# A change to a kernel

A Trainium2 kernel in raw Bass. Each change is traced through the code before it is run; then its result is given, and at the end why.

## The inputs

From the reference program:

~~~python
D_MODEL = 1024
BATCH = 1
SEQ = 512
DEPTH = 2
N_MIXERS = 2
N_NSA_LAYERS = (DEPTH + 1) // 2
N_RG_LAYERS = DEPTH // 2
EPS = 1e-6
NSA_HEADS = 16
NSA_GROUPS = 4
NSA_HPG = NSA_HEADS // NSA_GROUPS
HEAD_DIM = 64
CMP_STRIDE = 16
CMP_BLOCK = 2 * CMP_STRIDE
CMP_HIDDEN = 256
SEL_BLOCK = 64
SEL_TOP_N = 8
WINDOW = 512
Q_BLOCK = 128
N_BRANCH = 3
Q_DIM = NSA_HEADS * HEAD_DIM
KV_DIM = NSA_GROUPS * HEAD_DIM
NSA_IN = Q_DIM + 6 * KV_DIM + N_BRANCH * NSA_HEADS
RNN_WIDTH = 1408
RNN_BLOCKS = 16
RNN_BLOCK_W = RNN_WIDTH // RNN_BLOCKS
CONV_WIDTH = 4
RG_C = 8.0
FFN_HIDDEN = ((8 * D_MODEL // 3 + 255) // 256) * 256
N_ATTN_LAYERS = (DEPTH + 1) // 2
N_RWKV_LAYERS = DEPTH // 2
DA_HEADS = 8
DA_HEAD_DIM = D_MODEL // (2 * DA_HEADS)
DA_QBLOCK = 128
RMS_EPS = 1e-5
RW_HEAD = 64
RW_HEADS = D_MODEL // RW_HEAD
RW_DECAY_LORA = max(32, int(round(1.8 * D_MODEL ** 0.5 / 32)) * 32)
RW_AAA_LORA = max(32, int(round(1.8 * D_MODEL ** 0.5 / 32)) * 32)
RW_GN_EPS = 64e-5
def setup_inputs(seed=0):
    out = dict(first_inputs(seed))
    for name, value in second_inputs(seed + 1).items():
        if name != "x":
            out[name + "_2"] = value
    return out
def setup_inputs(seed=0):
    import zlib
    import numpy as np
    out = dict(_drawn_inputs(seed))
    spreads = {}
    factors = {'nsa_cmp_pos': 3.14,
     'nsa_q_gain': 5.862,
     'nsa_k_gain': 5.378,
     'rg_b_a': 8.0,
     'rg_b_x': 8.0,
     'attn_subln_g_2': 6.655,
     'rw_w1_2': 8.0,
     'rw_w2_2': 8.0,
     'rw_a0_2': 5.053,
     'rw_k_k_2': 7.627,
     'rw_k_a_2': 5.778,
     'rw_lnx_g_2': 21.73,
     'rw_lnx_b_2': 25.229,
     'moe_rg_b_2': 4.776,
     'moe_re_b_2': 6.945}
    for name, (base, spread) in spreads.items():
        noise = np.random.default_rng([zlib.crc32(name.encode()), seed]).standard_normal(out[name].shape)
        drawn = base * np.exp(spread * noise) if base else spread * noise
        out[name] = __import__('jax').numpy.asarray(drawn.astype(out[name].dtype))
    for name, factor in factors.items():
        out[name] = (out[name] * factor).astype(out[name].dtype)
    return out
~~~

## The kernel

This version passes the check below. Parts that the changes do not touch are left out, as marked.

~~~python
import math
from contextlib import ExitStack
import concourse.bass as bass
from concourse import mybir
F32 = mybir.dt.float32
F32R = mybir.dt.float32r
BF16 = mybir.dt.bfloat16
I32 = mybir.dt.int32
U32 = mybir.dt.uint32
P = 128
SEQ = 512
D = 1024
KD = D // P
TC = SEQ // P
# ... lines 15 to 28 left out
        self.eng, self.sem, self.n, self.base = eng, sem, 0, None
    def link(self, ins):
        self.n += 1
        ins.then_inc(self.sem, 1)
        self.eng.wait_ge(self.sem, self.n if self.base is None else self.base + self.n)
        return ins
# ... lines 35 to 62 left out
class EarlyWeights:
    def __init__(self, B, name, st, kt, cols, loads, tile=None, head=0, second=False, side="left"):
        self.B, self.head = B, head
# ... lines 66 to 69 left out
        if second:
            self.second = st.enter_context(B.nc.sbuf_tensor(name + "_w1", [P, kt, cols], F32))
# ... lines 72 to 89 left out
def dense(B, name, n, tiles, kt, kp, width, loads, x, act_body=None, dve_body=None, unrolled=False, xhi=None, xlo=None, is_split=False, pool_body=None, dve_head=None, norm=None, early=None, sp_tail=None, slots=None, coming=None):
# ... lines 91 to 101 left out
        ps = st.enter_context(nc.psum_tensor(name + "_ps", [P, 2 * tiles, SEQ], F32))
# ... lines 103 to 112 left out
        ahead = early is not None and early.second is not None
# ... lines 114 to 262 left out
        last = B.nc.tensor.matmul(out[c * 32:(c + 1) * 32, 0:P], B.ones_d[:, 0:32], src[:, c * P:(c + 1) * P], start=(k == 0), stop=(k == KD - 1))
# ... lines 264 to 266 left out
        last = B.nc.tensor.matmul(out[:, c * P:(c + 1) * P], B.ident[:, 32 * c:32 * c + 1].broadcast_to([P, P]), rows, start=True, stop=True)
    return last
class RmsModulate:
    def __init__(self, B, name, st, gain, layer, part, scaled, rstd, summed_early=False):
        nc = B.nc
        self.summed_early = summed_early
        self.B, self.gain, self.layer, self.part, self.t, self.rstd = B, gain, layer, part, scaled, rstd
        self.coef = st.enter_context(nc.sbuf_tensor(name + "_coef", [P, KD], F32))
        self.ps = st.enter_context(nc.psum_tensor(name + "_ps", [P, SEQ], F32))
        self.act_squared, self.dve_squared = B.sem(name + "_act_squared"), B.sem(name + "_dve_squared")
        self.summed, self.rooted, self.coef_ready, self.inverted, self.spreaded, self.scaled = (B.sem(f"{name}_{s}") for s in (
            "summed", "rooted", "coef_ready", "inverted", "spreaded", "scaled"))
# ... lines 279 to 281 left out
        B = self.B
# ... lines 283 to 285 left out
        B = self.B
# ... lines 287 to 289 left out
        B = self.B
# ... lines 291 to 301 left out
        B = self.B
# ... lines 303 to 305 left out
        B = self.B
# ... lines 307 to 309 left out
        B, ALU = self.B, self.B.ALU
        B.nc.vector.scalar_tensor_tensor(out=self.coef[:], in0=B.modT[:, self.layer, self.part + 1], scalar=1.0,
                                         in1=B.cols(self.gain, self.layer * KD, KD), op0=ALU.add, op1=ALU.mult).then_inc(self.coef_ready, 1)
# ... lines 313 to 319 left out
        B, ALU = self.B, self.B.ALU
        B.nc.vector.scalar_tensor_tensor(out=self.t[:, k], in0=B.xT[:, k], scalar=self.coef[:, k:k + 1], in1=self.ps[:],
                                         op0=ALU.mult, op1=ALU.mult).then_inc(self.scaled, 1)
    def remainder(self, k, xlo, xhi):
        B, ALU = self.B, self.B.ALU
        return B.nc.vector.scalar_tensor_tensor(out=xlo, in0=self.t[:, k], scalar=B.modT[:, self.layer, self.part, k:k + 1],
                                                in1=xhi.bitcast(F32), op0=ALU.add, op1=ALU.subtract)
# ... lines 327 to 330 left out
        ps = st.enter_context(nc.psum_tensor("c_ps", [P, 7, 512], F32))
# ... lines 332 to 338 left out
        psM, psR = ps[:, 6], ps[:, 0]
        x_loaded, v_first, v_loaded = B.sem("x_loaded"), B.sem("v_first"), B.sem("v_loaded")
        B.cmp_mask = st.enter_context(nc.sbuf_tensor("c_cmp_mask", [P, TC, 32], F32))
        B.router_loaded = nc.alloc_semaphore("router_loaded")
        B.ahead_loaded = [nc.alloc_semaphore(f"ahead_loaded{u}") for u in range(AHEAD)]
        B.y_dram = nc.dram_tensor("expert_rows", (ROOM * BLK, D), F32, kind="Internal").ap()
        pool_chain, turned, taken, masks_zero = B.sem("c_pool_chain"), B.sem("c_turned"), B.sem("c_taken"), B.sem("c_masks_zero")
        block = st.enter_context(nc.Block())
        B.vec = {}
# ... lines 348 to 469 left out
def add_mixed(B, layer, part, tiles=2):
# ... lines 471 to 477 left out
def ffn(B, layer, next_weights=None):
# ... lines 479 to 482 left out
    with ExitStack() as st:
# ... lines 484 to 493 left out
        with ExitStack() as s2:
# ... lines 495 to 497 left out
            gated = s2.enter_context(nc.sbuf_tensor(f"ffn{layer}_silu", [P, 2, SEQ], F32))
# ... lines 499 to 519 left out
def nsa(B):
# ... lines 521 to 532 left out
    with ExitStack() as st:
# ... lines 534 to 548 left out
        sel = x_scope.enter_context(nc.sbuf_tensor("cp_sel", [P, 2, 2, HD], F32))
# ... lines 550 to 562 left out
        with ExitStack() as s2:
# ... lines 564 to 585 left out
            psH = s2.enter_context(nc.psum_tensor("cp_psH", [P, 2, 2, P], F32))
            psR = (psH[:, 0], psT[:, 0:2 * P].rearrange("p (o c) -> p o c", c=P))
            psO = s2.enter_context(nc.psum_tensor("cp_psO", [P, SEQ], F32))
            psG = psS[:, 0:TC * 64].rearrange("p (c n) -> p c n", n=64)
            psV = psO[:, 0:4 * HD].rearrange("p (g d) -> p g d", d=HD)
# ... lines 591 to 600 left out
            spread, scaled, heads_ready, r_hi = (B.sem("cp_" + s) for s in ("spread", "scaled", "heads_ready", "r_hi"))
# ... lines 602 to 720 left out
            def _(dve):
# ... lines 722 to 736 left out
                def scale(u):
# ... lines 738 to 784 left out
def nsa_attention(B, projT, kz, kcz, vnat, vcz, gates, ohi, olo, early):
    nc, A, ACT, ALU = B.nc, B.A, B.ACT, B.ALU
    X = mybir.AxisListType.X
    UNITS = [(it, i, b) for it in range(8) for i in range(TC) for b in range(2)]
# ... lines 789 to 792 left out
    KEEP = 3
    with ExitStack() as st:
        sb = lambda name, shape, dt=F32: st.enter_context(nc.sbuf_tensor("na_" + name, shape, dt))
# ... lines 796 to 806 left out
        psT = st.enter_context(nc.psum_tensor("na_psT", [P, 2, SEQ], F32))
        psO = st.enter_context(nc.psum_tensor("na_psO", [P, SEQ], F32))
        psC = st.enter_context(nc.psum_tensor("na_psC", [P, SEQ], F32))
        scored, maxed, exped, inverted, normed, turned = (B.sem("na_" + s) for s in ("scored", "maxed", "exped", "inverted", "normed", "turned"))
# ... lines 811 to 983 left out
        def _(act):
            def exps(v):
# ... lines 986 to 989 left out
                for h in range(2):
                    nc.scalar.activation(prob[:, v % KEEP, h, 0:(i + 1) * P], psS[:, v % 2, h, 0:(i + 1) * P], ACT.Exp,
                                         bias=negm[:, v % 2, h:h + 1], accum_out=sums[:, v % KEEP, h:h + 1]).then_inc(exped, 1)
# ... lines 993 to 1100 left out
            def link(k, ins):
                ins.then_inc(conv_chain, 1)
                dve.wait_ge(conv_chain, i * 4 + (k + 2))
# ... lines 1104 to 1312 left out
ALPHA = (2 * 2) ** 0.25
# ... lines 1314 to 1330 left out
GROUPS, EPG = 4, 8
EXPERTS = GROUPS * EPG
HID = D // 2
BLK = 32
MAXB = EXPERTS + 2 * SEQ // BLK
ROOM = MAXB + 4
UNITS = 10
PARTS = 3
AHEAD = 2
# ... lines 1340 to 1343 left out
def diff_attention(B, early_in, right):
# ... lines 1345 to 1348 left out
    N = KD * TC
    LAST = TC - 1
    with ExitStack() as st:
# ... lines 1352 to 1355 left out
        with ExitStack() as s2:
# ... lines 1357 to 1363 left out
            KEEP = 3
# ... lines 1365 to 1370 left out
            psT = s2.enter_context(nc.psum_tensor("da_psT", [P, 2, SEQ], F32))
            psO = s2.enter_context(nc.psum_tensor("da_psO", [P, TC, P], F32))
            psV = s2.enter_context(nc.psum_tensor("da_psV", [P, TC, P], F32))
            scored, maxed, exped, combined, turned, taken, valued, o_taken, squared, v_turned, v_taken = (B.sem("da_" + x) for x in (
                "scored", "maxed", "exped", "combined", "turned", "taken", "valued", "o_taken", "squared", "v_turned", "v_taken"))
            summed, varied, rooted, scaled, o_turned, hi_taken, lo_taken, lam_prod, lam_summed, lam_exp, chain_sem = (B.sem("da_" + x) for x in (
# ... lines 1377 to 1380 left out
            gain = B.cols("attn_subln_g_2", 0, 1)
# ... lines 1382 to 1385 left out
            def _(sp):
# ... lines 1387 to 1389 left out
                sp.dma_start(spare, zero[:].unsqueeze(1).broadcast_to([P, (ROOM - EXPERTS) * BLK // P, D])).then_inc(cleared, 16)
                sp.wait_ge(cleared, 16)
            @block.tensor
            def _(pe):
# ... lines 1394 to 1430 left out
                def turn_out(n):
                    pe.wait_ge(scaled, n + 1)
# ... lines 1433 to 1441 left out
                nc.tensor.matmul(psV[:, 0, 0:2], B.ones[0:HD, :], t[0:HD, 0:2], start=True, stop=True).then_inc(lam_summed, 1)
# ... lines 1443 to 1462 left out
            def _(act):
                def exps(v):
# ... lines 1465 to 1467 left out
                    for c in range(2):
                        nc.scalar.activation(prob[:, v % KEEP, c, 0:keys(v)], psS[:, v % 2, c, 0:keys(v)], ACT.Exp,
                                             bias=negm[:, v % 2, c:c + 1], accum_out=sums[:, c, v:v + 1]).then_inc(exped, 1)
                def take_values(n):
# ... lines 1472 to 1474 left out
                    nc.scalar.activation(vnat[:, n % 2], psV[:], ACT.Copy).then_inc(v_taken, 1)
# ... lines 1476 to 1480 left out
                def copy(u):
# ... lines 1482 to 1484 left out
                    nc.scalar.activation(diffT[:, u % 2, 0:keys(u)], psT[:, u % 2, 0:keys(u)], ACT.Copy).then_inc(taken, 1)
                def root(m):
                    act.wait_ge(varied, m + 1)
                    part = slice(TC * PARTS[m][0], TC * (PARTS[m][-1] + 1))
                    nc.scalar.activation(ssq[:, part], ssq[:, part], ACT.Sqrt, scale=1.0 / P, bias=B.eps_ln[:, 0:1]).then_inc(rooted, 1)
                def take_out(n):
                    act.wait_ge(o_turned, n + 1)
                    nc.scalar.activation(ohi[:, n], psV[:].rearrange("p i q -> p (i q)"), ACT.Copy, scale=gain).then_inc(hi_taken, 1)
                act.wait_ge(lam_summed, 1)
                nc.scalar.activation(t[:, 2:4], psV[:, 0, 0:2], ACT.Exp).then_inc(lam_exp, 1)
# ... lines 1495 to 1520 left out
            def _(dve):
# ... lines 1522 to 1551 left out
                def scale(n):
                    f = lead[:, TC * n:TC * (n + 1)].unsqueeze(2).broadcast_to([P, TC, P])
                    nc.vector.tensor_tensor(onat[:, n], onat[:, n], f, ALU.mult).then_inc(scaled, 1)
# ... lines 1555 to 1598 left out
        B.ahead = [units[:, u] for u in range(AHEAD)]
        dense(B, "da_out", KD // 2, 2, KD, P, P,
              out_loads, None, dve_body=add_deepnorm(B), xhi=ohi, xlo=olo, is_split=True, early=early, sp_tail=lambda sp: ask_gate_and_up(B, sp, 0, B.ahead))
def norm_moe(B, layer, gain, bias, mixer=None):
    nc, A, ACT, ALU = B.nc, B.A, B.ACT, B.ALU
    N = f"moe{layer}_"
    X = mybir.AxisListType.X
    y_dram = B.y_dram
    KH = HID // P
    with ExitStack() as st:
        sb = lambda s, name, shape, dt=F32: s.enter_context(nc.sbuf_tensor(N + name, shape, dt))
# ... lines 1610 to 1613 left out
        with ExitStack() as s2:
            ring = sb(s2, "ring", [P, UNITS - AHEAD, KH, D])
            room = ring[:, UNITS - AHEAD - 1]
            unit = lambda u: B.ahead[u % UNITS] if u % UNITS < AHEAD else ring[:, u % UNITS - AHEAD]
            L = sb(s2, "L", [P, TC, GROUPS + EXPERTS])
            iota = sb(s2, "iota", [P, P], I32)
            iof = sb(s2, "iof", [P, P])
            ids = sb(s2, "ids", [P, TC], I32)
            idsf = sb(s2, "idsf", [P, TC])
            before = sb(s2, "before", [P, P])
            g4 = sb(s2, "g4", [P, 3, TC, GROUPS])
            g1 = sb(s2, "g1", [P, 10, TC])
            sel = sb(s2, "sel", [P, TC, GROUPS, EPG])
            e8 = sb(s2, "e8", [P, 5, TC, EPG])
            pick = sb(s2, "pick", [P, 3, TC, GROUPS, EPG])
            e32 = sb(s2, "e32", [P, 4, EXPERTS])
            blocks = sb(s2, "blocks", [P, EXPERTS], I32)
            ahead = sb(s2, "ahead", [P, TC, EXPERTS])
            where = sb(s2, "where", [P, TC, EXPERTS])
            destf = sb(s2, "destf", [P, 2 * TC])
            cur = sb(s2, "cur", [P, BLK])
            hot2, hot = sb(s2, "hot2", [P, 2, TC, BLK]), sb(s2, "hot", [P, TC, BLK])
            scratch = sb(s2, "scratch", [P, KD * BLK + 3 * P])
            xbT = scratch[:, 0:KD * BLK].rearrange("p (k t) -> p k t", t=BLK)
            hT = scratch[:, KD * BLK:KD * BLK + P]
# ... lines 1639 to 1656 stand in the diff
            loaded = B.ahead_loaded + [B.sem(f"{N}loaded{u}") for u in range(AHEAD, UNITS)]
            loaded_by = lambda u: 16 * (u // UNITS + 1 + (layer * len(range(u % UNITS, PARTS * EXPERTS, UNITS)) if u % UNITS < AHEAD else 0))
            keyed, rank_summed, placed, begin_summed, order_ready, plan_summed = (B.sem(N + s) for s in (
                "keyed", "rank_summed", "placed", "begin_summed", "order_ready", "plan_summed"))
# ... lines 1661 to 1666 left out
            key, higher, keyT, blocksT = (sel[:].rearrange("p c g e -> p (c g e)")[:, 32 * i:32 * i + 32] for i in range(4))
            turn, turnT, later, over = (L[:].rearrange("p c n -> p (c n)")[:, 32 * i:32 * i + 32] for i in range(4))
            psRank, psBegin, psPlan = ps[:, 3, 128:160], ps[:, 3, 160:192], ps[0:1, 3, 192:256]
# ... lines 1670 to 1686 left out
            def _(sp):
# ... lines 1688 to 1699 left out
                sp.wait_ge(normed, KD)
# ... lines 1701 to 1711 left out
            def _(pool):
                chain = Chain(pool, pool_chain)
                nc.gpsimd.iota(ids[:], pattern=[[P, TC]], base=0, channel_multiplier=1)
                chain.link(nc.gpsimd.iota(iota[:], pattern=[[1, P]], base=0, channel_multiplier=0))
# ... lines 1716 to 1721 stand in the diff
                    last = sum_by_chunk(B, psM, B.xT[:, k], k)
# ... lines 1723 to 1769 stand in the diff
                            last = nc.tensor.matmul(psX[j * BLK:(j + 1) * BLK].rearrange("p (q n) -> p q n", q=2), hot[:, c],
                                                    rows_of(c)[:, j::4], start=(c == 0), stop=(c == TC - 1))
                    last.then_inc(x_gathered, 1)
                def expert_block(b, e):
# ... lines 1774 to 1786 left out
                    pe.wait_ge(hot_ready, b + 2)
# ... lines 1788 to 1791 left out
                    for k in range(KH):
                        for j in range(4):
                            last = nc.tensor.matmul(psY[j * BLK:(j + 1) * BLK], hT[:, k * BLK:(k + 1) * BLK], unit(PARTS * e + 2)[:, k, j * 256:(j + 1) * 256],
                                                    start=(k == 0), stop=(k == KH - 1))
                    last.then_inc(down_done, 1)
# ... lines 1797 to 1802 stand in the diff
                    end = end_of(pe, e)
                    with pe.Fori(begin, end) as b:
                        expert_block(b, e)
                pe.wait_ge(down_done, end_of(pe, EXPERTS - 1))
# ... lines 1807 to 1810 left out
            def _(act):
                act.wait_ge(summed, 1)
                nc.scalar.activation(mean, psM[:, 0:P], ACT.Copy).then_inc(mean_taken, 1)
                for k in range(KD):
                    act.wait_ge(centred, k + 1)
                    if k >= 2:
                        act.wait_ge(varied, k - 1)
# ... lines 1818 to 1832 stand in the diff
                act.wait_ge(g_shifted, 1)
                nc.scalar.activation(g4[:, 1], g4[:, 0], ACT.Exp).then_inc(g_exped, 1)
                act.wait_ge(e_shifted, 1)
                nc.scalar.activation(g1[:, 6], g1[:, 5], ACT.Exp).then_inc(e_exped, 1)
                def gate_and_store(b, s, j):
# ... lines 1838 to 1844 left out
                    for q in range(4):
                        rows = y_dram[:, q * 256:(q + 1) * 256].rearrange("(b t) n -> t b n", t=BLK)[:, bass.ds(b, 1)].rearrange("t o n -> t (o n)")
                        act.dma_start(rows, y[q * BLK:(q + 1) * BLK, s]).then_inc(y_stored[s], 16)
# ... lines 1848 to 1853 left out
            def _(dve):
# ... lines 1855 to 1857 left out
                wide = lambda ap, n: ap.unsqueeze(2).broadcast_to([P, TC, n])
                dve.wait_ge(averaged, 1)
                for k in range(KD):
                    V.tensor_tensor(B.xT[:, k], B.xT[:, k], psM, ALU.subtract).then_inc(centred, 1)
# ... lines 1862 to 1879 stand in the diff
                    link(V.tensor_tensor(cand, value, wide(top, n), ALU.is_equal))
                    link(V.scalar_tensor_tensor(out=cand, in0=cand, scalar=-64.0, in1=index, op0=ALU.mult, op1=ALU.add))
                    link(V.tensor_reduce(low, cand, X, ALU.min))
                    link(V.tensor_tensor(hot, cand, wide(low, n), ALU.is_equal))
                index4 = iof[:, 0:GROUPS].unsqueeze(1).broadcast_to([P, TC, GROUPS])
                index8 = iof[:, 0:EPG].unsqueeze(1).broadcast_to([P, TC, EPG])
                first_max(lg, index4, g1[:, 0], g1[:, 1], g4[:, 2], g4[:, 2], GROUPS)
                V.tensor_tensor(g4[:, 0], lg, wide(g1[:, 0], GROUPS), ALU.subtract).then_inc(g_shifted, 1)
# ... lines 1888 to 1890 left out
                first_max(e8[:, 0], index8, g1[:, 2], g1[:, 3], e8[:, 1], e8[:, 2], EPG)
                link(V.scalar_tensor_tensor(out=e8[:, 3], in0=e8[:, 2], scalar=NEG, in1=e8[:, 0], op0=ALU.mult, op1=ALU.add))
                first_max(e8[:, 3], index8, g1[:, 4], g1[:, 3], e8[:, 1], e8[:, 4], EPG)
                V.tensor_tensor(g1[:, 5], g1[:, 4], g1[:, 2], ALU.subtract).then_inc(e_shifted, 1)
                for k in range(2):
# ... lines 1896 to 1901 stand in the diff
                    link(V.tensor_tensor(ahead[:, c + 1] if c < TC - 1 else e32[:, 0], ahead[:, c], psC[:, c], ALU.add))
                link(V.tensor_scalar(blocks[:], e32[:, 0], float(BLK - 1), None, ALU.add))
                link(V.tensor_scalar(blocks[:], blocks[:], 5, None, ALU.logical_shift_right))
                link(V.tensor_scalar(e32[:, 1], blocks[:], 1.0, None, ALU.max))
                head, some = slice(0, EXPERTS), slice(FIXED, EXPERTS)
                V.memset(key[:, 0:FIXED], -1.0e6)
                link(V.scalar_tensor_tensor(out=key[:, some], in0=e32[:, 1, some], scalar=64.0, in1=iof[:, some], op0=ALU.mult, op1=ALU.subtract))
# ... lines 1909 to 1915 stand in the diff
                assert math.gcd(free, stride) == 1 and all(stride * r // free == stride * r * (65536 // free + 1) >> 16 for r in range(free))
                link(V.tensor_scalar(blocks[:], psRank, float(stride * (65536 // free + 1)), None, ALU.mult))
                link(V.tensor_scalar(blocks[:], blocks[:], 16, None, ALU.logical_shift_right))
                link(V.tensor_scalar(over[:], blocks[:], -float(free), None, ALU.mult))
                link(V.scalar_tensor_tensor(out=turn[:, some], in0=psRank[:, some], scalar=float(stride), in1=over[:, some], op0=ALU.mult, op1=ALU.add))
# ... lines 1921 to 1926 left out
                link(V.scalar_tensor_tensor(out=where[:], in0=begin, scalar=float(BLK), in1=ahead[:], op0=ALU.mult, op1=ALU.add))
                flat = lambda k: pick[:, k].rearrange("p c g e -> p c (g e)")
                for k in range(2):
                    last = V.tensor_tensor(flat(k), flat(k), where[:], ALU.mult)
                link(last)
                for k in range(2):
# ... lines 1933 to 1945 stand in the diff
                V.tensor_copy(plan[:], psPlan).then_inc(plan_ready, 1)
                def turn_x(n):
                    dve.wait_ge(x_gathered, n + 1)
                    V.transpose(scratch[:, 0:KD * BLK], psX).then_inc(x_ready, 1)
                turn_x(0)
                make_hot(1)
# ... lines 1952 to 1975 left out
def combine_and_store(B, N, y_dram, dest, gate):
    nc, ACT, ALU = B.nc, B.ACT, B.ALU
    with ExitStack() as st:
        sb = lambda name, shape: st.enter_context(nc.sbuf_tensor(N + "e_" + name, shape, F32))
        yg, sq, done = sb("yg", [P, 2, TC, D]), sb("sq", [P, D]), sb("done", [P, TC, D])
        gain, bias = sb("gain", [P, D]), sb("bias", [P, D])
        scaled_ident, gate_diag = sb("scaled_ident", [P, P]), sb("gate_diag", [P, TC, P])
        total, less, spare, root, rstd = (sb(x, [P, TC]) for x in ("total", "less", "spare", "root", "rstd"))
        ps = st.enter_context(nc.psum_tensor(N + "e_ps", [P, TC, D], F32))
        got = [[B.sem(f"{N}e_got{k}{c}") for c in range(TC)] for k in range(2)]
        rows_loaded, ident_ready, diag_ready, weighed, summed, centre_ready, squared, rooted, inverted, gained, scaled, biased, x_ordered, finished, stored = (
            B.sem(N + "e_" + x) for x in ("rows_loaded", "ident_ready", "diag_ready", "weighed", "summed", "centre_ready", "squared", "rooted", "inverted", "gained", "scaled", "biased", "x_ordered", "finished", "stored"))
# ... lines 1988 to 1990 left out
        def _(pool):
# ... lines 1992 to 1995 left out
            for c in range(TC - 1):
                pool.wait_ge(scaled, c + 1)
                nc.gpsimd.tensor_tensor(done[:, c], done[:, c], bias[:], ALU.add).then_inc(biased, 1)
        @block.sync
        def _(sp):
            for T, name in ((gain, "ln2_g_2"), (bias, "ln2_b_2")):
                sp.dma_start(T[:], B.A[name][1:2, :].broadcast_to([P, D])).then_inc(rows_loaded, 16)
# ... lines 2003 to 2030 left out
        def _(act):
# ... lines 2032 to 2034 left out
            for c in range(TC):
# ... lines 2036 to 2038 left out
                nc.scalar.activation(sq[:], yg[:, 1, c], ACT.Square, bias=one(less, c), accum_out=one(spare, c)).then_inc(squared, 1)
                act.wait_ge(squared, c + 1)
                nc.scalar.activation(one(root, c), one(spare, c), ACT.Sqrt, scale=1.0 / D, bias=B.eps_ln[:, 0:1]).then_inc(rooted, 1)
                if c < TC - 1:
                    act.wait_ge(inverted, c + 1)
                    act.wait_ge(gained, c + 1)
                    nc.scalar.activation(done[:, c], done[:, c], ACT.Copy, scale=one(rstd, c)).then_inc(scaled, 1)
        @block.vector
        def _(dve):
            nc.vector.tensor_scalar(scaled_ident[:], B.ident[:], ALPHA, None, ALU.mult).then_inc(ident_ready, 1)
            for c in range(TC):
                nc.vector.tensor_scalar(gate_diag[:, c], B.ident[:], one(gate[:, 0], c), None, ALU.mult).then_inc(diag_ready, 1)
# ... lines 2051 to 2057 left out
            def gained_rows(c):
                dve.wait_ge(centre_ready, c + 1)
                nc.vector.scalar_tensor_tensor(out=done[:, c], in0=yg[:, 1, c], scalar=one(less, c), in1=gain[:], op0=ALU.add, op1=ALU.mult).then_inc(gained, 1)
            def finish(c, parts):
                dve.wait_ge(rooted, c + 1)
                nc.vector.reciprocal(one(rstd, c), one(root, c)).then_inc(inverted, 1)
# ... lines 2064 to 2068 left out
                for h in range(parts):
                    cols = slice(h * n, (h + 1) * n)
                    nc.vector.scalar_tensor_tensor(out=done[:, c, cols], in0=done[:, c, cols], scalar=one(rstd, c), in1=bias[:, cols], op0=ALU.mult, op1=ALU.add).then_inc(finished, 1)
# ... lines 2072 to 2079 left out
NCH = SEQ // CH
DECAY = math.exp(-0.5)
def rwkv_operands(B, dest, gate, AR, K, Bt, Vn, bonus, scale, l_dram, xt_dram, x_dram):
    nc, A, ACT, ALU = B.nc, B.A, B.ACT, B.ALU
    At, R, S = AR[:, 0], AR[:, 1], AR[:, 1]
# ... lines 2085 to 2090 left out
    with ExitStack() as st:
        sb = lambda s, name, shape, dt=F32: s.enter_context(nc.sbuf_tensor("ro_" + name, shape, dt))
# ... lines 2093 to 2110 left out
        V = sb(st, "V", [P, 2, SEQ])
# ... lines 2112 to 2114 left out
        ps = st.enter_context(nc.psum_tensor("ro_ps", [P, 8, SEQ], F32))
        proj, psO, psB, psV = ps[:, 0:2], ps[:, 2:4], ps[:, 2:4], ps[:, 6:8].rearrange("p q (c d) -> p q c d", d=HD)
# ... lines 2117 to 2139 left out
        total, less, spare, root, rstd, shift = (sb(st, "ln_" + x, [P, TC]) for x in ("total", "less", "spare", "root", "rstd", "shift"))
        got = [[B.sem(f"ro_ln_got{k}{c}") for c in range(TC)] for k in range(2)]
        x_taken, weighed, joined, centre_ready, row_squared, row_rooted, row_inverted, shift_ready, scaled, scaled_rest, turned, normed = (
# ... lines 2143 to 2296 left out
        def _(act):
# ... lines 2298 to 2342 left out
            for c in range(TC):
                nc.scalar.activation(xrow[:, c].rearrange("p (b i k) -> p b i k", b=KD, k=4), B.xT[:, :, at(c)].rearrange("p b (k i) -> p b i k", k=4), ACT.Copy,
                                     scale=ALPHA).then_inc(x_taken, 1)
# ... lines 2346 to 2565 left out
def rwkv(B, dest, gate, AR):
    nc, A, ACT, ALU = B.nc, B.A, B.ACT, B.ALU
    w_o = A["rw_w_o_2"][0].rearrange("(k p) n -> p k n", p=P)
    with ExitStack() as st:
        sb = lambda s, name, shape, dt=F32: s.enter_context(nc.sbuf_tensor("rw_" + name, shape, dt))
        pb = lambda s, name, shape: s.enter_context(nc.psum_tensor("rw_" + name, shape, F32))
        K = sb(st, "K", [P, KD, SEQ])
        Bt = sb(st, "B", [P, KD, SEQ])
# ... lines 2574 to 2577 left out
        scale = sb(st, "scale", [P, KD, NCH])
# ... lines 2579 to 2593 left out
        B.ahead = [AR[:, u].rearrange("p (k a) n -> p k (a n)", a=2) for u in range(AHEAD)]
# ... lines 2595 to 2597 left out
def rwkv_result(B, AR, K, Vn, bonus, mixed_g, g_w1, ohi, olo, early):
# ... lines 2599 to 2603 left out
    with ExitStack() as st:
        sb = lambda name, shape: st.enter_context(nc.sbuf_tensor("rwy_" + name, shape, F32))
        sums, rstd, gain = sb("sums", [P, 2, KD, NCH]), sb("rstd", [P, KD, NCH]), sb("gain", [P, KD, HD])
        sq = sb("sq", [P, 2, NCH, HD])
        w2, hid = sb("w2", [RP, 2, D]), sb("hid", [RP, 2, SEQ])
        ps = st.enter_context(nc.psum_tensor("rwy_ps", [P, 4, SEQ], F32))
        psO = st.enter_context(nc.psum_tensor("rwy_psO", [P, 2, SEQ], F32))
        psH = st.enter_context(nc.psum_tensor("rwy_psH", [RP, 2, SEQ], F32))
        sem = lambda name: B.sem("rwy_" + name)
        w2_loaded, gain_loaded, hidden, activated, produced, gate_taken = sem("w2_loaded"), sem("gain_loaded"), sem("hidden"), sem("activated"), sem("produced"), sem("gate_taken")
        summed, centred, squared, varied, rooted, chain_sem = sem("summed"), sem("centred"), sem("squared"), sem("varied"), sem("rooted"), sem("chain")
        valued, gained, scaled, added, turned, gated, hi_done = sem("valued"), sem("gained"), sem("scaled"), sem("added"), sem("turned"), sem("gated"), sem("hi_done")
# ... lines 2616 to 2730 left out
def inverses(B, dve, Ls, XTs, Xs, tmp, solve_sem, loaded, solved):
# ... lines 2732 to 2761 left out
    L, X = square(Ls), square(XTs)
# ... lines 2763 to 2802 left out
def wkv(B, AR, K, Bt, Vn, scale, l_dram, xt_dram, x_dram, bonus, mixed_g, tmp, g_w1):
    nc, ACT, ALU = B.nc, B.ACT, B.ALU
    A, R = 0, 1
    PQ, N = 4, 2 * NCH
# ... lines 2807 to 2811 left out
    with ExitStack() as st:
        sb = lambda name, shape: st.enter_context(nc.sbuf_tensor("wkv_" + name, shape, F32))
# ... lines 2814 to 2823 left out
        ps = st.enter_context(nc.psum_tensor("wkv_ps", [P, 8, SEQ], F32))
        sem = lambda name: B.sem("wkv_" + name)
# ... lines 2826 to 2887 left out
        def _(pe):
# ... lines 2889 to 2940 left out
            def ahead(n, part):
# ... lines 2942 to 3051 left out
    B = Build()
    B.nc, B.A, B.out = nc, A, out
    B.ACT, B.ALU = mybir.ActivationFunctionType, mybir.AluOpType
    held = []
    def sem(name):
        held.append(nc.alloc_semaphore(name))
        return held[-1]
    B.sem = sem
# ... lines 3060 to 3063 left out
    B.recycle = recycle
# ... lines 3065 to 3079 left out
    B.upper_copies = ("nsa_q_gain", "nsa_k_gain")
    B.vector_rows = [t0, t1, t2, t3, [flat("ada_b")]]
    def cols(name, start=0, n=None):
        name = {"q_gain": "nsa_q_gain", "k_gain": "nsa_k_gain"}.get(name, name)
        tile, at, count = B.vec[name]
        n = count if n is None else n
        return B.vecT[:, tile * P + at + start:tile * P + at + start + n]
    B.cols = cols
    B.gate_col = lambda layer, part, k: B.modT[:, layer, part, bass.ds(k, 1)]
    with ExitStack() as st:
        def sb(name, shape, dt=F32):
            return st.enter_context(nc.sbuf_tensor(name, shape, dt))
        B.xT = sb("xT", [P, KD, SEQ])
        B.ident = sb("ident", [P, P])
        B.ones_d = sb("ones_d", [P, P])
        B.ones_p = sb("ones_p", [P, P])
        B.ones = sb("ones", [P, P])
        B.head_mean = sb("head_mean", [P, P])
        B.causal = sb("causal", [P, P])
        B.ident_b = sb("ident_b", [P, P], BF16)
        B.causal_b = sb("causal_b", [P, P], BF16)
        B.cmp_mask_b = sb("cmp_mask_b", [P, TC, 32], BF16)
        B.half_in = sb("half_in", [P, 12, 24])
        B.half_out = B.ident[0:24, 0:24].rearrange("r (u h) -> r u h", h=2).unsqueeze(3).broadcast_to([24, 12, 2, HD])
        B.vecT = sb("vecT", [P, NV * P])
        B.cond = sb("cond", [P, KD])
# ... lines 3106 to 3142 left out
~~~

## The check

Each version is built for the chip and then run in the instruction-level simulator with its race detector on. The run must end, and the outputs must be finite and agree with the reference within bounds. A version can fail by a data race, a semaphore race, a deadlock, NaN or inf, wrong values, a read of memory that it has not written, or a refusal by the build. The simulator fills memory that was never written with NaN and refuses most reads of bytes that still belong to an earlier tile.

## Change 1, to the kernel above

~~~diff
--- before.py
+++ after.py
@@ -1639,18 +1639,26 @@
             gated, h = (scratch[:, c:c + P] for c in (KD * BLK + P, KD * BLK + 2 * P))
             y = sb(s2, "y", [P, 2, D // 4])
             LT = y[:, 0]
+            weighted_wr = sb(s2, "weighted_wr", [P, KD, GROUPS + EXPERTS])
+            added = sb(s2, "added", [P, GROUPS + EXPERTS])
+            rstd_of = sb(s2, "rstd_of", [P, TC])
             rows_of = lambda c: B.xT[:, :, c * P:(c + 1) * P]
             sq = (room[:, 0, 0:SEQ], room[:, 1, 0:SEQ])
             mean, rstd = room[:, 2, 0:P], room[:, 2, P:2 * P]
+            rstd_wide = room[:, 3, 0:SEQ]
+            BY_DVE = (KD - 2, KD - 1)
             ps = s2.enter_context(nc.psum_tensor(N + "ps", [P, 8, 512], F32))
             psM, psV, psX = ps[:, 0], ps[:, 1], ps[:, 6, 0:D // 4]
             psLT = [ps[q * HD:q * HD + GROUPS + EXPERTS, 2, 0:SEQ // 2] for q in range(2)]
             psL = [ps[:, bank, 0:2 * HD].rearrange("p (c n) -> p c n", c=2) for bank in (3, 0)]
-            psR, psC = (ps[:, b, 0:TC * EXPERTS].rearrange("p (c e) -> p c e", c=TC) for b in (0, 1))
+            psR, psC = (ps[:, b, 0:TC * EXPERTS].rearrange("p (c e) -> p c e", c=TC) for b in (0, 2))
+            psT, psAdd = ps[:, 3, 256:256 + P], ps[:, 3, 384:384 + GROUPS + EXPERTS]
             psG, psU, psGU, psY = ps[:, 3, 0:P], ps[:, 3, P:2 * P], ps[:, 3, 0:2 * P], ps[:, 5, 0:D // 4]
             summed, mean_taken, averaged, centred, squared, varied, rooted, inverted, spreaded = (B.sem(N + s) for s in (
                 "summed", "mean_taken", "averaged", "centred", "squared", "varied", "rooted", "inverted", "spreaded"))
             scaled, normed, logits_summed, logits_taken = (B.sem(N + s) for s in ("scaled", "normed", "logits_summed", "logits_taken"))
+            wr_weighted, add_summed, rstd_turned, rstd_taken, dve_scaled = (B.sem(N + s) for s in (
+                "wr_weighted", "add_summed", "rstd_turned", "rstd_taken", "dve_scaled"))
             x_turned, x_taken, logits_done, chain_sem, pool_chain = (B.sem(N + s) for s in ("x_turned", "x_taken", "logits_done", "chain", "pool_chain"))
             g_shifted, g_exped, e_shifted, e_exped, picked, ranked = (B.sem(N + s) for s in ("g_shifted", "g_exped", "e_shifted", "e_exped", "picked", "ranked"))
             cur_ready, hot_compared, hot_ready, x_gathered, plan_ready = (B.sem(N + s) for s in ("cur_ready", "hot_compared", "hot_ready", "x_gathered", "plan_ready"))
@@ -1716,6 +1724,14 @@
                 chain.link(nc.gpsimd.memset(before[:], 0.0))
                 chain.link(nc.gpsimd.affine_select(out=before[:], in_=before[:], compare_op=ALU.is_ge, fill=1.0, base=0,
                                                    pattern=[[-1, P]], channel_multiplier=1))
+                pool.wait_ge(B.router_loaded, 16 * 8)
+                nc.gpsimd.tensor_tensor(weighted_wr[:], B.wr[:, layer], B.cols(gain, layer * KD, KD).unsqueeze(2).broadcast_to([P, KD, GROUPS + EXPERTS]),
+                                        ALU.mult).then_inc(wr_weighted, 1)
+                pool.wait_ge(rstd_taken, 1)
+                pool.wait_ge(logits_summed, 1)
+                for k in range(KD):
+                    if k not in BY_DVE:
+                        nc.gpsimd.tensor_tensor(B.xT[:, k], B.xT[:, k], rstd_wide, ALU.mult).then_inc(scaled, 1)
             @block.tensor
             def _(pe):
                 for k in range(KD):
@@ -1723,47 +1739,54 @@
                 last.then_inc(summed, 1)
                 pe.wait_ge(mean_taken, 1)
                 spread_chunks(B, psM, mean).then_inc(averaged, 1)
+                pe.wait_ge(B.router_loaded, 16 * 8)
+                nc.tensor.matmul(psAdd, B.ones[0:1, :], B.br[:, layer], start=True, stop=False)
+                for k in range(KD):
+                    last = nc.tensor.matmul(psAdd, B.cols(bias, layer * KD + k, 1).broadcast_to([P, P]), B.wr[:, layer, k], start=False, stop=(k == KD - 1))
+                last.then_inc(add_summed, 1)
+                pe.wait_ge(wr_weighted, 1)
+                def logits(k):
+                    pe.wait_ge(centred, k + 1)
+                    for q in range(2):
+                        last = nc.tensor.matmul(psLT[q], weighted_wr[:, k], B.xT[:, k, q * 256:(q + 1) * 256], start=(k == 0), stop=(k == KD - 1))
+                    return last
                 for k in range(KD):
                     pe.wait_ge(squared, k + 1)
                     sum_by_chunk(B, psV, sq[k % 2], k).then_inc(varied, 1)
+                    if k % 2:
+                        logits(k // 2)
+                for k in range(KD // 2, KD):
+                    last = logits(k)
+                last.then_inc(logits_summed, 1)
                 pe.wait_ge(inverted, 1)
+                nc.tensor.transpose(psT, rstd, B.ident[:]).then_inc(rstd_turned, 1)
                 spread_chunks(B, psV, rstd).then_inc(spreaded, 1)
-                pe.wait_ge(B.router_loaded, 16 * 8)
-                for q in range(2):
-                    nc.tensor.matmul(psLT[q], B.br[:, layer], B.ones[0:1, 0:1].broadcast_to([1, SEQ // 2]), start=True, stop=False)
-                for k in range(KD):
-                    pe.wait_ge(normed, k + 1)
-                    for q in range(2):
-                        last = nc.tensor.matmul(psLT[q], B.wr[:, layer, k], B.xT[:, k, q * 256:(q + 1) * 256], start=False, stop=(k == KD - 1))
-                last.then_inc(logits_summed, 1)
                 def turn_rows(u):
-                    c, q = u // 2, u % 2
+                    c, q = u % TC, u // TC
+                    pe.wait_ge(normed, 4 * (q + 1))
                     if u >= 4:
                         pe.wait_ge(x_taken, u - 3)
                     for k in range(4):
                         last = nc.tensor.transpose(ps[:, 4 + u % 4, k * P:(k + 1) * P], B.xT[:, 4 * q + k, c * P:(c + 1) * P], B.ident[:])
                     last.then_inc(x_turned, 1)
-                turn_rows(0)
-                turn_rows(1)
                 pe.wait_ge(logits_taken, 2)
                 for c in range(TC):
                     rows = slice(HD * (c // 2), HD * (c // 2) + GROUPS + EXPERTS)
                     last = nc.tensor.transpose(psL[c // 2][:, c % 2, 0:36], LT[rows, (c % 2) * P:(c % 2 + 1) * P], B.ident[rows, rows])
                 last.then_inc(logits_done, 1)
-                for u in range(2, 2 * TC):
-                    turn_rows(u)
                 pe.wait_ge(picked, 1)
                 pe.wait_ge(pool_chain, 3)
                 both = pick[:, 2].rearrange("p c g e -> p c (g e)")
                 nc.tensor.matmul(psC, B.ones[:], both, start=True, stop=True)
                 nc.tensor.matmul(psR, before[:], both, start=True, stop=True).then_inc(ranked, 1)
+                for u in range(TC):
+                    turn_rows(u)
                 pe.wait_ge(keyed, 1)
                 nc.tensor.matmul(psRank, B.ones[0:EXPERTS], higher[0:EXPERTS], start=True, stop=True).then_inc(rank_summed, 1)
                 pe.wait_ge(placed, 1)
                 nc.tensor.matmul(psBegin, blocksT[0:EXPERTS, 0:1].broadcast_to([EXPERTS, P]), later[0:EXPERTS], start=True, stop=True).then_inc(begin_summed, 1)
-                pe.wait_ge(order_ready, 1)
-                nc.tensor.matmul(psPlan[:, 0:EXPERTS], over[0:EXPERTS, 0:1], higher[0:EXPERTS], start=True, stop=True)
-                nc.tensor.matmul(psPlan[:, EXPERTS:], idsf[0:EXPERTS, 0:1], higher[0:EXPERTS], start=True, stop=True).then_inc(plan_summed, 1)
+                for u in range(TC, 2 * TC):
+                    turn_rows(u)
                 def gather(n):
                     for c in range(TC):
                         for j in range(4):
@@ -1797,6 +1820,9 @@
                 pe.wait_ge(x_taken, 2 * TC)
                 pe.wait_ge(hot_ready, 1)
                 gather(0)
+                pe.wait_ge(order_ready, 1)
+                nc.tensor.matmul(psPlan[:, 0:EXPERTS], over[0:EXPERTS, 0:1], higher[0:EXPERTS], start=True, stop=True)
+                nc.tensor.matmul(psPlan[:, EXPERTS:], idsf[0:EXPERTS, 0:1], higher[0:EXPERTS], start=True, stop=True).then_inc(plan_summed, 1)
                 pe.wait_ge(plan_ready, 1)
                 for e in range(EXPERTS):
                     begin = 0 if e == 0 else end_of(pe, e - 1)
@@ -1818,15 +1844,21 @@
                     nc.scalar.activation(sq[k % 2], B.xT[:, k], ACT.Square).then_inc(squared, 1)
                 act.wait_ge(varied, KD)
                 nc.scalar.activation(rstd, psV[:, 0:P], ACT.Sqrt, bias=B.eps_ln[:, 0:1]).then_inc(rooted, 1)
-                for k in range(KD):
-                    act.wait_ge(scaled, k + 1)
-                    nc.scalar.activation(B.xT[:, k], B.xT[:, k], ACT.Identity, bias=B.cols(bias, layer * KD + k, 1),
-                                         scale=B.cols(gain, layer * KD + k, 1)).then_inc(normed, 1)
                 act.wait_ge(logits_summed, 1)
                 for q in range(2):
                     nc.scalar.activation(LT[q * HD:q * HD + GROUPS + EXPERTS], psLT[q], ACT.Copy).then_inc(logits_taken, 1)
+                act.wait_ge(spreaded, 1)
+                nc.scalar.activation(rstd_wide, psV, ACT.Copy).then_inc(rstd_taken, 1)
                 for u in range(2 * TC):
-                    c, q = u // 2, u % 2
+                    c, q = u % TC, u // TC
+                    if c == 0:
+                        for k in range(4 * q, 4 * q + 4):
+                            if k in BY_DVE:
+                                act.wait_ge(dve_scaled, BY_DVE.index(k) + 1)
+                            else:
+                                act.wait_ge(scaled, k + 1)
+                            nc.scalar.activation(B.xT[:, k], B.xT[:, k], ACT.Identity, bias=B.cols(bias, layer * KD + k, 1),
+                                                 scale=B.cols(gain, layer * KD + k, 1)).then_inc(normed, 1)
                     act.wait_ge(x_turned, u + 1)
                     nc.scalar.activation(rows_of(c)[:, 4 * q:4 * q + 4].rearrange("p g (k i) -> p g k i", k=KH),
                                          ps[:, 4 + u % 4].rearrange("p (g i k) -> p g k i", g=4, k=KH), ACT.Copy).then_inc(x_taken, 1)
@@ -1862,18 +1894,20 @@
                 dve.wait_ge(pool_chain, 1)
                 link(V.tensor_copy(iof[:], iota[:]))
                 V.tensor_copy(idsf[:], ids[:])
-                V.tensor_copy(cur[:], iota[:, 0:BLK]).then_inc(cur_ready, 1)
+                V.tensor_copy(cur[:], iota[:, BLK:2 * BLK]).then_inc(cur_ready, 1)
                 link(V.memset(e32[:, 2], 1.0))
                 link(V.memset(ahead[:, 0], 0.0))
                 dve.wait_ge(rooted, 1)
                 V.reciprocal(rstd, rstd).then_inc(inverted, 1)
-                dve.wait_ge(spreaded, 1)
-                dve.wait_ge(centred, KD)
-                for k in range(KD):
-                    V.tensor_tensor(B.xT[:, k], B.xT[:, k], psV, ALU.mult).then_inc(scaled, 1)
+                dve.wait_ge(add_summed, 1)
+                V.tensor_copy(added[:], psAdd)
+                dve.wait_ge(rstd_turned, 1)
+                link(V.tensor_copy(rstd_of[:], psT.rearrange("p (c x) -> p c x", c=TC)[:, :, 0]))
                 dve.wait_ge(logits_done, 1)
-                V.tensor_copy(L[:, 0:2], psL[0][:, :, 0:36])
-                link(V.tensor_copy(L[:, 2:4], psL[1][:, :, 0:36]))
+                for q in range(2):
+                    last = V.tensor_tensor(L[:, 2 * q:2 * q + 2], psL[q][:, :, 0:36], rstd_of[:, 2 * q:2 * q + 2].unsqueeze(2).broadcast_to([P, 2, 36]), ALU.mult)
+                link(last)
+                link(V.tensor_tensor(L[:], L[:], added[:].unsqueeze(1).broadcast_to([P, TC, 36]), ALU.add))
                 lg = L[:, :, 0:GROUPS]
                 def first_max(value, index, top, low, cand, hot, n):
                     link(V.tensor_reduce(top, value, X, ALU.max))
@@ -1896,6 +1930,11 @@
                     last = V.tensor_tensor(pick[:, k], of_group, e8[:, 2 + 2 * k].unsqueeze(2).broadcast_to([P, TC, GROUPS, EPG]), ALU.mult)
                 link(last)
                 V.tensor_tensor(pick[:, 2], pick[:, 0], pick[:, 1], ALU.add).then_inc(picked, 1)
+                dve.wait_ge(spreaded, 1)
+                dve.wait_ge(centred, KD)
+                dve.wait_ge(logits_summed, 1)
+                for k in BY_DVE:
+                    V.tensor_tensor(B.xT[:, k], B.xT[:, k], psV, ALU.mult).then_inc(dve_scaled, 1)
                 dve.wait_ge(ranked, 1)
                 link(V.tensor_copy(ahead[:, 1], psC[:, 0]))
                 for c in range(1, TC):
@@ -1909,7 +1948,11 @@
                 V.transpose(blocksT[head], e32[head, 1])
                 link(V.transpose(keyT[head], key[head]))
                 V.tensor_tensor(higher[head], keyT[head], key[head], ALU.is_gt).then_inc(keyed, 1)
-                V.tensor_tensor(ahead[:], ahead[:], psR, ALU.add)
+                link(V.tensor_tensor(ahead[:], ahead[:], psR, ALU.add))
+                of_first = pick[:, 2].rearrange("p c g e -> p c (g e)")[:, :, 0]
+                link(V.scalar_tensor_tensor(out=g1[:, 9], in0=ahead[:, :, 0], scalar=1.0, in1=of_first, op0=ALU.add, op1=ALU.mult))
+                V.tensor_tensor(hot[:], iof[:, 1:BLK + 1].unsqueeze(1).broadcast_to([P, TC, BLK]), g1[:, 9].unsqueeze(2).broadcast_to([P, TC, BLK]),
+                                ALU.is_equal).then_inc(hot_ready, 1)
                 link(V.tensor_scalar(turn[:, 0:FIXED], iof[:, 0:FIXED], -float(FIXED), None, ALU.add))
                 dve.wait_ge(rank_summed, 1)
                 free, stride = EXPERTS - FIXED, 17
@@ -1933,13 +1976,12 @@
                     last = V.tensor_reduce(destf[:, k * TC:(k + 1) * TC], flat(k), X, ALU.add)
                 link(last)
                 def make_hot(n):
-                    dve.wait_ge(cur_ready, n + 1)
+                    dve.wait_ge(cur_ready, n)
                     V.tensor_tensor(hot2[:], cur[:].unsqueeze(1).unsqueeze(1).broadcast_to([P, 2, TC, BLK]),
                                     destf[:].rearrange("p (k c) -> p k c", k=2).unsqueeze(3).broadcast_to([P, 2, TC, BLK]), ALU.is_equal).then_inc(hot_compared, 1)
-                    dve.wait_ge(hot_compared, n + 1)
+                    dve.wait_ge(hot_compared, n)
                     V.tensor_tensor(hot[:], hot2[:, 0], hot2[:, 1], ALU.add).then_inc(hot_ready, 1)
                     V.tensor_scalar(cur[:], cur[:], float(BLK), None, ALU.add).then_inc(cur_ready, 1)
-                make_hot(0)
                 V.transpose(over[head], e32[head, 3])
                 V.scalar_tensor_tensor(out=higher[head], in0=turnT[head], scalar=float(FIXED), in1=iof[head, head], op0=ALU.add, op1=ALU.is_equal).then_inc(order_ready, 1)
                 dve.wait_ge(plan_summed, 1)
~~~

### Trace

1. The hunks, in order.
- H1: new SBUF tiles `weighted_wr` [128,8,36], `added`, `rstd_of`; `rstd_wide = room[:, 3, 0:512]`; `psC` moves from bank 1 to bank 2; `psT` (bank 3, columns 256:384) and `psAdd` (bank 3, 384:420); five new semaphores.
- H2: Pool writes `weighted_wr`, then scales `xT[:, k]` for k=0..5 by `rstd_wide` and increments `scaled`.
- H3: PE sums `psAdd`, forms the logits from centred x between and after the variance sums, and transposes `rstd` into `psT`. `turn_rows` is reordered, waits on `normed`, and moves after `ranked` and `begin_summed`.
- H4: the `psPlan` matmuls move after `gather(0)`.
- H5: ACT copies `psV` to `rstd_wide`; gain and bias are applied inside the u loop.
- H6: `cur` starts at 32; DVE copies `psAdd` and `psT`, then scales and shifts `L`.
- H7: DVE scales k=6,7 from `psV`.
- H8: the first `hot` is built from `ahead[:, :, 0]`.
- H9: `make_hot` waits drop by one; `make_hot(0)` is removed.

2. Bank map. Bank 0: `psM`, `psL[1]`, `psR`. Bank 1: `psV`. Bank 2: `psLT`, `psC`. Bank 3: `psL[0]` 0:128, `psRank`, `psBegin`, `psPlan` 192:256, `psT`, `psAdd`. Banks 4..7: row transposes; `psX` is in bank 6. The Trainium skill, PSUM — Partial Sum Buffer, states that two engines in one bank and quadrant collide even at different columns, so each engine pair is guarded by bank.

3. `psAdd` accumulation. The group starts with `start=True` and ends before any other bank 3 write, so no other start clears its bits midway. Later starts clear bits only, and the data stays for DVE.

4. Bank 3, DVE read of `psAdd` against the PE write of `psT`. The DVE stream runs:
- `dve.wait_ge(rooted, 1)`
- `V.reciprocal(rstd, rstd).then_inc(inverted, 1)`
- `dve.wait_ge(add_summed, 1)`
- `V.tensor_copy(added[:], psAdd)`
- `dve.wait_ge(rstd_turned, 1)`

The PE stream runs `pe.wait_ge(inverted, 1)` and then `nc.tensor.transpose(psT, rstd, B.ident[:]).then_inc(rstd_turned, 1)`.

Does anything separate the copy from the transpose? `add_summed` reached 1 long before, ahead of the variance sums, so that wait passes at once. The copy follows the reciprocal directly, reading bank 3 on partitions 0..127. The increment of `inverted` releases the transpose, which writes bank 3 on partitions 0..127. The copy carries no increment, and PE waits on nothing that follows it. DVE's wait on `rstd_turned` stands after the copy. The transpose is released by the completion of the reciprocal that the copy directly follows, and nothing orders the two: they are unordered and close in time. PE may still be finishing `logits(4..7)`, which shifts timing but adds no order. Columns 384:420 and 256:384 are disjoint, but bank and quadrants are shared: a PSUM bank conflict.

5. Bank 3, DVE read of `psT` against the PE write of `psL[0]`. DVE: `wait_ge(rstd_turned, 1)`, then `link(V.tensor_copy(rstd_of[:], psT...))`. PE after the transpose: `spread_chunks` into bank 1, `pe.wait_ge(logits_taken, 2)`, then transposes for c=0,1 into `psL[0]`. `logits_taken` comes from ACT, which waits on `logits_summed` only. No wait ties PE to the `rstd_of` copy; `link` holds only DVE itself. This is a second unordered pair in bank 3, partly hidden in time by the four spread matmuls.

6. Bank 1, ACT against DVE. ACT reads `psV` after `act.wait_ge(spreaded, 1)` for `rstd_wide`. DVE reads `psV` for k=6,7 after `picked`. Is the ACT copy done by then? The ACT program places the whole u loop before `act.wait_ge(g_shifted, 1)`, which raises a larger question, taken in step 7.

7. Order of the ACT stream. As printed, the u loop ends the hunk at old line 1832, and line 1833 is `act.wait_ge(g_shifted, 1)` followed by the `Exp` that increments `g_exped`, then `e_exped`. So ACT reaches both exps only after u=7.
- u=0 waits `scaled` 1..4 (Pool, after `rstd_taken`, reachable), then `x_turned >= 1`.
- `turn_rows(0)` on PE now follows `pe.wait_ge(picked, 1)` and the `ranked` matmul.
- `picked` on DVE follows `e_shifted` and the `pick` products. The printed lines between `g_shifted` and `picked` show no wait on `g_exped` or `e_exped`; lines 1888 to 1890 are left out. The selection uses `first_max` results, which need no exp.
- u=4 needs `dve_scaled` 1,2 (after `picked`) and `x_turned >= 5`, which follows `keyed` and `placed`. The printed DVE lines up to `keyed` wait on `ranked` only.

The DVE waits on `g_exped` and `e_exped` are not printed. In the old order the u loop also preceded the exps, but depended on nothing from DVE's routing. A cycle forms only if those waits precede `placed`; the printed lines show no such cycle.

Back to step 6: no printed line orders DVE's `psV` read after `rstd_taken`. DVE waits on `spreaded`, `centred` and `logits_summed` only. The long routing chain lies between in time, yet this is a third unordered pair, two readers in bank 1.

8. `xT` hazards. Pool's in-place scale waits on `logits_summed`, so PE's reads are over; `rstd_taken` follows ACT's squares through `varied`, `spreaded`. ACT waits `scaled` k+1 for k=0..5, matching Pool's six increments in k order; k=6,7 use `dve_scaled` 1,2. `normed` reaches 4 at u=0 and 8 at u=4, matching `4 * (q + 1)`. The in-place row copy for (c,q) writes `xT[:, 4q:4q+4, c*128:(c+1)*128]`, the block transpose u has finished reading. One remainder: SP waits `normed >= KD` before lines left out, and `rstd_wide`'s last Pool read (k=5) precedes `normed` 6, which covers a later load into `room`.

9. Bank 2. `psC` is written after `logits_taken >= 2`, so ACT's reads of `psLT` are complete. The move keeps `psV` intact for the k=6,7 reads. Closed by `pe.wait_ge(logits_taken, 2)`.

10. Banks 4..7. u=4..7 wait `x_taken >= u - 3`, i.e. 1..4, the copy out of the same bank. `gather(0)` into bank 6 waits `x_taken >= 8`.

11. Counts. `cur_ready` is 1 after the copy; `make_hot(1)` waits 1, compares with 32..63, increments `hot_compared` to 1, waits 1, raises `hot_ready` to 2. `expert_block(0)` waits `hot_ready >= 2`. The counts agree. `make_hot(1)` overwrites `hot` after `x_gathered >= 1`.

12. Values. Logits equal rstd·(gain·wr)ᵀx_c + biasᵀwr + br, as before. The transpose of `rstd` puts chunk c's token p at `psT[p, 32c]`, which `[:, :, 0]` selects. The first `hot` assumes expert 0 begins at block 0; `FIXED` is left out. Pool operands are all SBUF.

13. Weighing. Step 4 is met first and is missing its order on every schedule: a PE write and a DVE read of bank 3, the write released by the reciprocal that the read directly follows. Steps 5 and 7 add later bank pairs. A deadlock through the unprinted exp waits is possible but would come later. The forecast is a data race by PSUM bank conflict.

Verdict before the run: it fails with a data race (chance of passing: 17 in 100).

### Result

The version failed with a data race.

~~~text
PsumBankConflict: PSUM bank conflict (core 0): PE WRITE(moe0_ps) and the earlier DVE READ(moe0_ps) both use PSUM bank 3, partitions 0-31, and nothing orders them: the earlier instruction is DVE instruction #1103 and engine PE is only synchronized with DVE instructions through #1102.
Prior Instruction I-15859 : DVE TensorCopy wait:S[moe0_add_summed]>=1 out=[dt.float32@moe0_added_set:[[36, 128], [1, 36]]] in=[dt.float32@moe0_ps_set+1920:[[4096, 128], [1, 36]]] 
Current Instruction I-12368 :  PE Matmult wait:S[moe0_inverted]>=1 out=[dt.float32@moe0_ps_set+1792:[[4096, 128], [1, 128]]] in=[dt.float32@ident_set:[[128, 128], [1, 128]], dt.float32@moe0_ring_set+30848:[[32768, 128], [1, 128]]] start_tensor_calc=True stop_tensor_calc=True is_transpose=True tile_size=(128, 128) tile_position=(0, 0)  update:S[moe0_rstd_turned]++1
~~~

## Trying a fix

Step 4 found it: PE's transpose of `rstd` into `psT` waits `moe0_inverted`, raised by DVE #1102, while `tensor_copy(added[:], psAdd)` is #1103, also bank 3. The copy belongs before the reciprocal. Steps 5 and 6 name the same slip at `rstd_of` and `rstd_taken`, mended too.

~~~diff
--- before.py
+++ after.py
@@ -1771,4 +1771,5 @@
                     last.then_inc(x_turned, 1)
                 pe.wait_ge(logits_taken, 2)
+                pe.wait_ge(inverted, 2)
                 for c in range(TC):
                     rows = slice(HD * (c // 2), HD * (c // 2) + GROUPS + EXPERTS)
@@ -1898,10 +1899,11 @@
                 link(V.memset(e32[:, 2], 1.0))
                 link(V.memset(ahead[:, 0], 0.0))
+                dve.wait_ge(add_summed, 1)
+                V.tensor_copy(added[:], psAdd)
                 dve.wait_ge(rooted, 1)
                 V.reciprocal(rstd, rstd).then_inc(inverted, 1)
-                dve.wait_ge(add_summed, 1)
-                V.tensor_copy(added[:], psAdd)
                 dve.wait_ge(rstd_turned, 1)
-                link(V.tensor_copy(rstd_of[:], psT.rearrange("p (c x) -> p c x", c=TC)[:, :, 0]))
+                V.tensor_copy(rstd_of[:], psT.rearrange("p (c x) -> p c x", c=TC)[:, :, 0]).then_inc(inverted, 1)
+                dve.wait_ge(inverted, 2)
                 dve.wait_ge(logits_done, 1)
                 for q in range(2):
@@ -1934,4 +1936,5 @@
                 dve.wait_ge(centred, KD)
                 dve.wait_ge(logits_summed, 1)
+                dve.wait_ge(rstd_taken, 1)
                 for k in BY_DVE:
                     V.tensor_tensor(B.xT[:, k], B.xT[:, k], psV, ALU.mult).then_inc(dve_scaled, 1)
~~~

The increment of `inverted` now follows the `psAdd` copy. Its second count follows the `rstd_of` copy and holds back `psL[0]`; it is ordered after PE's wait for 1 through `rstd_turned`. DVE's `psV` reads follow ACT's. None of the new waits depends on later work of its own engine, so no cycle appears. The remaining risk is a fault in left-out lines, such as another use of `g1[:, 9]`, the exp waits or `FIXED`. A pass is likelier than not. Chance of passing: 77 in 100.

The patched version passed the check.

The pass confirms that the copy of `psAdd` ahead of the reciprocal closes the reported pair; the patched version was not run on a chip. It cures the fault. The second count of `inverted` and the wait on `rstd_taken` were not run alone. Given up are the overlaps of the `psAdd` copy with PE's transpose, of the `rstd_of` copy with the `psL[0]` transposes, and of two `psV` readers. The forecast's doubts rested on left-out lines.

## Why change 1 failed

The rule comes from the Trainium skill, PSUM — Partial Sum Buffer: two engines in one bank and quadrant must be ordered, even at disjoint columns. Before the change, the printed DVE reads of bank 3 began with `psL[0]`, behind `logits_done`. On a chip an overlap raises `PSUM_COLLISION` with status 1004, and the reader mostly gets wrong data; this kernel on a chip is not run.

The trace in hindsight. Step 4 decided it and named the reported pair. Step 2 omits `psG`, `psU`, `psGU` in bank 3 and `psY` in bank 5, without effect. Step 7 is wrong that the printed DVE lines up to `keyed` wait on `ranked` only: they also wait on `spreaded`, `centred` and `logits_summed`, as its own last paragraph says, but none of these needs the exps, so its conclusion stands. The pairs of step 5 (`psT` read against the `psL[0]` write) and of steps 6 and 7 (two `psV` readers) are not in the report, so no run shows them as a failure. Both lack an order in the printed lines, and the patched version orders the first by `pe.wait_ge(inverted, 2)` and the second by `dve.wait_ge(rstd_taken, 1)`. Steps 7, 8 and 12 rested on left-out lines: the exp waits, SP's loads, `FIXED`. The patched version keeps the order of the ACT stream and the values, which settles the deadlock and value doubts for the simulator.

To carry over. When a change places new PSUM views in spare columns of a bank already in use, pair every two accesses of that bank by different engines among PE, ACT and DVE that share a quadrant, two reads included, and find what orders them. An increment on one DVE instruction does not cover the DVE instruction after it.
